# A change to a kernel

A Trainium2 kernel in Tile. Each change is traced through the code before it is run; then its result is given, and at the end why.

## The inputs

From the reference program:

~~~python
D_MODEL = 1024
BATCH = 1
SEQ = 512
DEPTH = 2
HEAD_DIM = 64
ROPE_DIM = HEAD_DIM // 4
ROPE_THETA = 500000.0
NORM_EPS = 1e-6
NEG_INF = -1e30
FORCE_SCORE = 1e6
MOBA_HEADS = D_MODEL // (2 * HEAD_DIM)
MOBA_BLOCK = 256
MOBA_TOPK = 3
MOBA_QCHUNK = 32
DIFF_HEADS = D_MODEL // (4 * HEAD_DIM)
DIFF_VDIM = 2 * HEAD_DIM
DIFF_QCHUNK = 128
MOBA_W = MOBA_HEADS * HEAD_DIM
DIFF_QK_W = DIFF_HEADS * 2 * HEAD_DIM
DIFF_V_W = DIFF_HEADS * DIFF_VDIM
EVEN_IN = 3 * MOBA_W + 2 * DIFF_QK_W + DIFF_V_W
EVEN_MIX = MOBA_W + DIFF_V_W
NSA_HEADS = D_MODEL // HEAD_DIM
NSA_GROUP = 4
NSA_KV_HEADS = NSA_HEADS // NSA_GROUP
CMP_BLOCK = 32
CMP_STRIDE = 16
CMP_HIDDEN = 256
SLC_BLOCK = 64
SLC_TOPN = 16
WINDOW = 512
NSA_QCHUNK = 16
NSA_Q_W = NSA_HEADS * HEAD_DIM
NSA_KV_W = NSA_KV_HEADS * HEAD_DIM
ODD_IN = NSA_Q_W + 6 * NSA_KV_W + 3 * NSA_HEADS
ODD_MIX = NSA_Q_W
MOE_GROUPS = 4
MOE_PER_GROUP = 4
MOE_EXPERTS = MOE_GROUPS * MOE_PER_GROUP
MOE_TOPK = 2
MOE_FF = 256
def setup_inputs(seed: int = 0) -> dict:
    key = jax.random.key(seed)
    ks = jax.random.split(key, 28)
    D = D_MODEL
    def nrm(k, shape, std):
        return jax.random.normal(k, shape, jnp.float32) * std
    return {
        'x': nrm(ks[0], (BATCH, SEQ, D), 1.0),
        'c': nrm(ks[1], (BATCH, D), 1.0),
        'norm1_g': 1.0 + nrm(ks[2], (DEPTH, D), 0.02),
        'norm2_g': 1.0 + nrm(ks[3], (DEPTH, D), 0.02),
        'final_g': 1.0 + nrm(ks[4], (D,), 0.02),
        'ada_w': nrm(ks[5], (DEPTH, D, 6 * D), 0.5 * D ** -0.5),
        'ada_b': nrm(ks[6], (DEPTH, 6 * D), 0.02),
        'ev_w_in': nrm(ks[7], (N_EVEN, D, EVEN_IN), D ** -0.5),
        'ev_w_out': nrm(ks[8], (N_EVEN, EVEN_MIX, D), EVEN_MIX ** -0.5),
        'ev_lambda': nrm(ks[9], (N_EVEN, 4, HEAD_DIM), 0.1),
        'ev_subln_g': 1.0 + nrm(ks[10], (N_EVEN, DIFF_VDIM), 0.02),
        'od_w_in': nrm(ks[11], (N_ODD, D, ODD_IN), D ** -0.5),
        'od_w_out': nrm(ks[12], (N_ODD, ODD_MIX, D), ODD_MIX ** -0.5),
        'od_cmp_pos': nrm(ks[13], (N_ODD, 2, CMP_BLOCK, HEAD_DIM), 0.1),
        'od_cmp_w1': nrm(ks[14], (N_ODD, 2, CMP_BLOCK * HEAD_DIM, CMP_HIDDEN), (CMP_BLOCK * HEAD_DIM) ** -0.5),
        'od_cmp_b1': nrm(ks[15], (N_ODD, 2, CMP_HIDDEN), 0.01),
        'od_cmp_w2': nrm(ks[16], (N_ODD, 2, CMP_HIDDEN, HEAD_DIM), CMP_HIDDEN ** -0.5),
        'od_cmp_b2': nrm(ks[17], (N_ODD, 2, HEAD_DIM), 0.01),
        'moe_wg': nrm(ks[18], (DEPTH, D, MOE_GROUPS), D ** -0.5),
        'moe_bg': nrm(ks[19], (DEPTH, MOE_GROUPS), 0.01),
        'moe_we': nrm(ks[20], (DEPTH, D, MOE_EXPERTS), D ** -0.5),
        'moe_be': nrm(ks[21], (DEPTH, MOE_EXPERTS), 0.01),
        'moe_w_gate': nrm(ks[22], (DEPTH, MOE_EXPERTS, D, MOE_FF), D ** -0.5),
        'moe_w_up': nrm(ks[23], (DEPTH, MOE_EXPERTS, D, MOE_FF), D ** -0.5),
        'moe_w_down': nrm(ks[24], (DEPTH, MOE_EXPERTS, MOE_FF, D), MOE_FF ** -0.5),
    }
def setup_inputs(seed=0):
    import zlib
    import numpy as np
    out = dict(_drawn_inputs(seed))
    spreads = {}
    factors = {'norm1_g': 8.0,
     'norm2_g': 3.867,
     'final_g': 8.384,
     'ev_lambda': 8.0,
     'ev_subln_g': 8.0,
     'od_cmp_pos': 5.939,
     'od_cmp_b1': 8.0,
     'od_cmp_b2': 26.249,
     'moe_bg': 7.323,
     'moe_be': 8.0}
    for name, (base, spread) in spreads.items():
        noise = np.random.default_rng([zlib.crc32(name.encode()), seed]).standard_normal(out[name].shape)
        drawn = base * np.exp(spread * noise) if base else spread * noise
        out[name] = jnp.asarray(drawn.astype(out[name].dtype))
    for name, factor in factors.items():
        out[name] = (out[name] * factor).astype(out[name].dtype)
    return out
~~~

## The kernel

This version passes the check below. Parts that the changes do not touch are left out, as marked.

~~~python
import math
from contextlib import ExitStack, contextmanager
import concourse.bass as bass
import concourse.tile as tile
from concourse import mybir
from concourse.masks import make_identity
from concourse._compat import with_exitstack
F32 = mybir.dt.float32
F32R = mybir.dt.float32r
BF = mybir.dt.bfloat16
I32 = mybir.dt.int32
AF = mybir.ActivationFunctionType
ALU = mybir.AluOpType
AX = mybir.AxisListType
D = 1024
S = 512
NT = 4
KC = 8
EPS = 1e-6
NEXP = 16
FF = 256
CAP = 96
SLOT_TILES = NEXP * CAP // 128
# ... lines 24 to 29 stand in the diff
WB = 5
QO = (0, 1)
BGP = 0
SCP = 0
LAMBDA_INIT = 0.8 - 0.6 * math.exp(-0.3 * 0)
@with_exitstack
def hybrid_kernel(ctx: ExitStack, tc: tile.TileContext, A: dict, out: bass.AP, dbg=None):
    nc = tc.nc
    PSUM = bass.MemoryType.PSUM
    def mkpool(name, side="left"):
        return tc.tile_pool(name=name, bufs=1, side=side, reuse_waits="tile")
    cst = ctx.enter_context(mkpool("cst"))
    wp = ctx.enter_context(mkpool("wp"))
    dr = ctx.enter_context(tc.tile_pool(name="dr", bufs=1, space=bass.MemoryType.DRAM))
    pp = ctx.enter_context(tc.tile_pool(name="pp", bufs=1, space=PSUM))
    def ps(tag, dt=F32):
        return pp.tile([128, 512], dt, name="ps" + tag, tag=tag, bufs={"S": 3, "P": 2, "T": 2, "O": 1}[tag])
# ... lines 47 to 51 left out
    def dump(name, ap):
        if dbg is not None and name in dbg:
            nc.sync.dma_start(dbg[name], ap)
    X = cst.tile([128, NT, D], F32, name="X")
    x = [X[:, i, :] for i in range(NT)]
    wr = cst.tile([128, KC, 20], F32, name="wr")
    br = cst.tile([128, 20], F32, name="br")
    g1 = cst.tile([128, D], F32, name="g1")
    idw = wp.tile([128, 4, 256], F32, name="w", tag="w", bufs=WB)[:, 0, :128]
# ... lines 61 to 64 left out
    identb = cst.tile([128, 128], BF, name="identb")
    nc.gpsimd.tensor_copy(identb, ident)
    onesb = cst.tile([128, 1], BF, name="onesb")
# ... lines 68 to 70 left out
    def load_const(name, shape, dt=F32):
        o = cst.tile(shape, dt, name="c_" + name)
        def load(pool):
# ... lines 74 to 76 left out
            tc.keep_in_program_order(nc.scalar.dma_start(t, A[name]))
            if dt != F32:
                nc.vector.tensor_copy(o, t)
        late.append(load)
# ... lines 81 to 83 left out
    cmask = load_const("k_cmask", [128, 128], BF)
    zmask = load_const("k_zmask", [128, NT])
    tri = load_const("k_tri", [128, 128], BF)
    iotas = load_const("k_iota", [128, CAP], BF)
    cmpmT = load_const("k_cmpmaskT", [128, S], BF)
# ... lines 89 to 97 left out
    def evac(o, i, n, which=None):
        ca, cd = n / 1.2 + 60, n / 0.96 + 65
        if which == "a" or (which is None and load["a"] + ca <= load["d"] + cd):
# ... lines 101 to 104 left out
            nc.vector.tensor_copy(o, i)
    ct = cst.tile([128, KC], F32, name="ct")
    nc.sync.dma_start(ct, A["c"].rearrange("a (p k) -> p (a k)", k=KC))
    ce = cst.tile([128, KC], F32, name="ce")
    nc.scalar.activation(ce, ct, AF.Exp, scale=-1.0)
    nc.vector.tensor_scalar(ce, ce, 1.0, None, op0=ALU.add)
    nc.vector.reciprocal(ce, ce)
    cs = cst.tile([128, KC, 32], F32, name="cs")
    nc.gpsimd.memset(cs, 0.0)
# ... lines 114 to 119 stand in the diff
        if rows == "p":
            v = src.rearrange("(p k) c -> p k c", k=KC)
        else:
            v = src.rearrange("(k p) c -> p k c", p=128)
        nc.sync.dma_start(t[:, :, o:o + n], v[:, 4 * q:4 * q + 4, c0:c0 + n])
        return t
    def ada_half(l, part, c, pool, keep=None):
        p = ps("S")
        ts = []
        for q in range(2):
            ts.append(raw_piece(A["ada_w"][l], q, part * D + c * 256, 256))
        for q in QO:
            for k in range(4):
                nc.tensor.matmul(p[32 * k:32 * k + 32, :256], cs[:, 4 * q + k, :], ts[q][:, k, :],
                                 start=(q == QO[0]), stop=(q == QO[1]), tile_position=(0, 32 * k))
        if keep is not None:
# ... lines 136 to 140 left out
    def mod_col(l, part, name, rows="(p k) -> p k"):
        t4 = wp.tile([128, 4, KC], F32, name="mc4", tag="mc4", bufs=1)
        for j in range(4):
            nc.sync.dma_start(t4[:, j, :], modp[l][part][j].rearrange(rows, k=KC))
        b = wp.tile([128, KC], F32, name="mcb", tag="mcb", bufs=2)
        nc.sync.dma_start(b, A["ada_b"][l, part * D:(part + 1) * D].rearrange(rows, k=KC))
        o = cst.tile([128, KC], F32, name=name)
# ... lines 148 to 150 left out
    def mod_affine(l, sh, sc, g_ap, nm, rows="(p k) -> p k"):
        g = wp.tile([128, KC], F32, name="mcg", tag="mcg", bufs=1)
        nc.sync.dma_start(g, g_ap.rearrange(rows, k=KC))
        s = mod_col(l, sc, f"s{nm}", rows)
        nc.vector.scalar_tensor_tensor(s, s, 1.0, g, op0=ALU.add, op1=ALU.mult)
        return s, mod_col(l, sh, f"b{nm}", rows)
    def mod_store(l, part, i):
        o = mod_col(l, part, f"g{l}_{part}")
        nc.sync.dma_start(modg[l][i].rearrange("a (p k) -> p (a k)", k=KC), o)
    def rstd_of(ms, n, count, eps=None, out=None):
        r = wp.tile([128, 4], F32, name="rstd", tag="rstd", bufs=3)
        nh = wp.tile([128, 4], F32, name="nh", tag="nh", bufs=3)
        nc.gpsimd.memset(nh, -0.5)
        if eps is None:
# ... lines 165 to 167 left out
        if out is None:
# ... lines 169 to 171 left out
    def normed(xs, ns):
        for i in range(NT):
            ms = wp.tile([128, 1], F32, name="ms", tag="ms", bufs=4)
            nc.scalar.activation(ns[i], xs[i], AF.Square, accum_out=ms)
            r = rstd_of(ms, 1, D)
            if i % 2:
                nc.gpsimd.tensor_scalar(ns[i], xs[i], r[:, 0:1], 1.0, op0=ALU.mult, op1=ALU.mult)
            else:
                nc.vector.tensor_scalar(ns[i], xs[i], r[:, 0:1], None, op0=ALU.mult)
    def split(hi, lo, src, n, pool_lo=False):
        nc.scalar.copy(hi, src)
        e = nc.gpsimd if pool_lo else nc.vector
        e.tensor_tensor(lo, src, hi.bitcast(F32), op=ALU.subtract)
        cost(n / 1.2 + 93, 0 if pool_lo else n / 0.96 + 65)
    def feat(ns, s, b, hi, lo, pool, ks=range(KC), rows="p"):
        for k in ks:
            t = ps("T")
            for i in range(NT):
                nc.tensor.transpose(t[:, i * 128:(i + 1) * 128],
                                    ns[i][:, k::KC] if rows == "p" else ns[i][:, k * 128:(k + 1) * 128], ident)
            f = pool.tile([128, S], F32, name="ftmp", tag="raw", bufs=2)
            nc.vector.tensor_scalar(f, t, s[:, k:k + 1], b[:, k:k + 1], op0=ALU.mult, op1=ALU.add)
            split(hi[:, k, :], lo[:, k, :], f, S, pool_lo=(k % 2 == 1))
    def product(xh, xl, cols, consume, pool, rows="p", scale=None, qs=(0, 1), pk=4, banks=("P", "S"), by_rows=False):
        n = sum(c[2] for c in cols)
        per = 2 if n <= 256 and not by_rows else 1
        held = []
        pk, sk = (pk, 2) if n <= 256 else (2, 1)
        banks = [ps(banks[0]) for _ in range(2)] + [ps(banks[1]) for _ in range(NT // per - 2)]
        def row(i, k):
# ... lines 202 to 204 left out
            for v, (xx, ww) in enumerate(((xh, wh), (xl, wh), (xh, wl))):
# ... lines 206 to 208 left out
        for q in qs:
            for h in range(4 // pk):
                w = wp.tile([128, 1024], F32, name="w", tag="w", bufs=WB)[:, :pk * n]
                w = w.rearrange("p (k c) -> p k c", c=n)
                o = 0
                for src, c0, m in cols:
                    v = src.rearrange("(p k) c -> p k c", k=KC) if rows == "p" else \
                        src.rearrange("(k p) c -> p k c", p=128)
# ... lines 217 to 219 left out
                for k4 in range(pk):
                    if k4 % sk == 0:
                        w2 = w[:, k4:k4 + sk]
                        if scale is not None:
                            nc.vector.tensor_tensor(w2, w2, scale[:, None, :].to_broadcast([128, sk, n]), op=ALU.mult)
# ... lines 225 to 229 left out
                    held.append((wh[:, k4 % sk], wl[:, k4 % sk]))
# ... lines 231 to 242 left out
    class Background:
# ... lines 244 to 246 left out
        def add(self, gen):
            self.q.append(gen)
# ... lines 249 to 262 left out
    def run(gen):
        for _ in gen:
            pass
    class Attn:
        def __init__(self, pool, top, rows):
            self.pool, self.top, self.rows = pool, top, rows
            self.hi = pool.tile([128, KC, S], F32R, name="hTh", tag="hTh", bufs=1)
            self.lo = top.tile([128, KC, S], F32R, name="hTl", tag="hTl", bufs=1)
        def proj(self, cols, consume, **how):
            return product(self.hi, self.lo, cols, consume, self.top, rows=self.rows, **how)
# ... lines 273 to 285 left out
        def q_tile(self):
            return self.pool.tile([128, 4, S], F32R, name="qT", tag="qT", bufs=2)
        def k_tile(self):
            return self.pool.tile([128, 4, 2, S], F32R, name="kT", tag="kT", bufs=2)
        def q_chunk(self, w, c0, qT, **how):
            pool = self.pool
            def use(i, p):
                raw = self.top.tile([128, 4, 64], F32, name="raw", tag="raw", bufs=2)
                nc.scalar.activation(raw, p.rearrange("p (h d) -> p h d", h=4), AF.Copy, scale=0.125)
                cost(300)
                self.rope(raw, i, 4)
                st = pool.tile([128, 4, 128], F32R, name="qst", tag="st", bufs=2)
                split(st[:, :, 0:64], st[:, :, 64:128], raw, 256)
                t = ps("T", F32R)
                for h in range(4):
                    nc.tensor.transpose(t[:, h * 128:(h + 1) * 128], st[:, h, :], identr)
                evac(qT[:, :, i * 128:(i + 1) * 128], t.bitcast(F32).rearrange("p (h t) -> p h t", h=4), 512)
            return self.proj([(w, c0, 256)], use, **how)
        def k_chunk(self, w, c0, kT):
            pool = self.pool
            def use(i, p):
# ... lines 307 to 309 left out
                st = pool.tile([128, 4, 192], F32R, name="kst", tag="st", bufs=2)
# ... lines 311 to 320 left out
        def scores(self, qh, kh):
            pool = self.pool
            sm = pool.tile([128, NT], F32, name="sm", tag="sm", bufs=6)
            P = []
# ... lines 325 to 328 left out
                    bank = ps("S")
# ... lines 330 to 364 left out
        t = [pool.tile([128, 2, S], F32, name="oT", tag="nrm", bufs=4) for _ in range(4)]
        return [t[k // 2][:, k % 2, :] for k in range(8)]
    def even_attn(l, bp, ns, ada, mlp):
        with mkpool(f"at{l}") as pool, mkpool(f"top{l}") as top:
            at = Attn(pool, top, "k")
            w = A["ev_w_in"][0]
            groups = [(1536, 2048, 2560), (1792, 2304, 2816), (0, 512, 1024), (256, 768, 1280)]
# ... lines 372 to 377 left out
            ct_ = ps("O")
# ... lines 379 to 390 left out
                p = ps("O")
# ... lines 392 to 421 left out
            oT = alloc_o(bp)
# ... lines 423 to 442 left out
            def moba_pair(hh, qT, kT, v):
                heads = []
                for h in (hh % 4, hh % 4 + 1):
                    P, sm = at.scores(qT[:, h], kT[:, h])
# ... lines 447 to 453 left out
                    o = ps("O")
# ... lines 455 to 475 left out
                o = ps("O")
# ... lines 477 to 503 left out
            for gi in range(4):
                na = N_ADA[gi + 1] if gi < 3 else len(ada)
                if gi < 3:
                    nxt, gens = group_proj(gi + 1)
# ... lines 508 to 531 left out
    def odd_attn(l, bp, ns, ada, mlp):
        s1, b1 = mod_affine(l, 0, 1, A["norm1_g"][l], f"a{l}")
        with mkpool(f"at{l}") as pool, mkpool(f"top{l}") as top:
# ... lines 535 to 548 left out
            def use_c(a):
                def use(i, p):
# ... lines 551 to 559 left out
            def compress(a):
                posr = small([16, 2, 64], "posr")
                nc.sync.dma_start(posr, A["od_cmp_pos"][0, a].rearrange("(h l) d -> l h d", h=2))
                pt = ps("O")
# ... lines 564 to 574 left out
                hid = ps("S")
# ... lines 576 to 598 left out
                nc.scalar.activation(ht, ht, AF.Tanh, scale=math.sqrt(2.0 / math.pi))
                nc.vector.scalar_tensor_tensor(ht, ht, 1.0, hx, op0=ALU.add, op1=ALU.mult)
                nc.vector.tensor_scalar(ht, ht, 0.5, None, op0=ALU.mult)
                if a == 0:
                    w2 = small([128, 2, 2, 64], "w2")
                    b2 = small([128, 1], "b2k")
                    for v in range(2):
                        nc.sync.dma_start(w2[:, :, v, :], A["od_cmp_w2"][0, a].rearrange("(p o) d -> p o d", o=2))
                        nc.sync.dma_start(b2[64 * v:64 * v + 64], A["od_cmp_b2"][0, a].rearrange("(d a) -> d a", a=1))
                    kc = ps("O")
# ... lines 609 to 615 left out
                else:
                    w2 = small([128, 2, 2, 64], "w2")
                    nc.sync.dma_start(w2[:, :, 0, :], A["od_cmp_w2"][0, a].rearrange("(p o) d -> p o d", o=2))
                    b2 = small([128, 64], "b2v")
                    nc.sync.dma_start(b2, A["od_cmp_b2"][0, a:a + 1].to_broadcast([128, 64]))
# ... lines 621 to 623 left out
                    for g in range(4):
                        vc = ps("O")
# ... lines 626 to 634 left out
            oT = alloc_o(bp)
            ksT, kwT = at.k_tile(), at.k_tile()
            def use_vw(i, p):
                evac(vw[:, i, :], p[:, :256], 256)
                nc.scalar.activation(gt[:, i, :], p[:, 256:304], AF.Exp, scale=-1.0)
# ... lines 640 to 646 left out
            def cmp_probs(g, qT):
                st = ps("S")
                nc.tensor.matmul(st, identb, cmpmT, start=True, stop=False, skip_group_check=True)
                for v in range(2):
                    for h in range(4):
                        nc.tensor.matmul(st[32 * h:32 * h + 32, :], cmpK[:, v, g * 32:g * 32 + 32].bitcast(F32),
                                         qT[:, h, :].bitcast(F32), start=False, stop=(v == 1),
                                         skip_group_check=True, tile_position=(0, 32 * h))
                ss = top.tile([128, S], F32, name="ss", tag="raw", bufs=2)
                evac(ss, st, 512)
# ... lines 657 to 675 left out
                pcT = pool.tile([128, S], F32, name="pcT", tag="pcT", bufs=2)
# ... lines 677 to 679 left out
            def finish_last(*next_pair):
                if pend:
                    g, h0, b, heads, v, pcT = pend.pop()
                    if b == 0:
                        acc[0] = ps("O")
# ... lines 685 to 688 left out
                    if b == 1:
                        for h in (h0, h0 + 1):
                            r0 = 64 * (h % 2)
                            n0 = slice(32 * h, 32 * h + 32)
                            nc.tensor.matmul(o[r0:r0 + 64, :], cmpV[n0, g, :], pcT[n0, :], start=False, stop=True,
                                             tile_position=(32 * h, r0))
                        evac(oT[(g * 4 + h0) // 2], o, 512)
                if next_pair:
                    pend.append(next_pair)
            acc = [None]
            def group(g, qT, per):
                pcT = cmp_probs(g, qT)
                for h0 in (0, 2):
                    for b, (kT, v) in enumerate(((ksT, vs), (kwT, vw))):
                        heads = []
                        for h in (h0, h0 + 1):
                            P, sm = at.scores(qT[:, h], kT[:, g])
                            bg.step(per)
                            nc.vector.reciprocal(sm, sm)
                            nc.vector.tensor_tensor(sm, sm, g3[:, :, g * 4 + h, 1 + b], op=ALU.mult)
                            at.normalise(P, sm)
                            heads.append(P)
# ... lines 711 to 713 left out
            for g in range(4):
                if g < 3:
                    nq = at.q_tile()
                    na = -(-len(ada) // (3 - g))
                    extra = [ada_units([ada.pop(0)], top) for _ in range(na)]
# ... lines 719 to 721 left out
                else:
                    mlp.prepare()
                    bg.add(out_half(l, A["od_w_out"][0], 0, oT, pool, "hTh", top))
# ... lines 725 to 731 left out
            for k in range(8):
                dump(f"oT{l}_{k}", oT[k])
            run(out_half(l, A["od_w_out"][0], 1, oT, top, "hTl", top, mlp))
    def out_half(l, w, half, oT, pool, tag, top, rt=None):
        o2 = pool.tile([128, 2, 4, S], F32R, name="o2", tag=tag, bufs=1)
        for k in range(4):
            split(o2[:, 0, k], o2[:, 1, k], oT[4 * half + k], S, pool_lo=(k % 2 == 1))
            yield
        for c in range(4):
            cc = slice(c * 256, (c + 1) * 256)
            def use(i, p):
# ... lines 743 to 746 left out
            last = rt is not None and c == 3
            for _ in product(o2[:, 0], o2[:, 1], [(w, c * 256, 256)], use, top, rows="k", scale=g1[:, cc],
                             qs=(half,), by_rows=last):
                yield
            if rt is not None:
# ... lines 752 to 758 left out
    def mixed(gens, extra, each=12):
        m, n = each * len(gens), len(extra)
        done = i = 0
        for g in gens:
            for _ in g:
                i += 1
                yield
                while done < n and done * m < i * n:
                    done += 1
                    for _ in extra.pop(0):
                        yield
        while extra:
            for _ in extra.pop(0):
                yield
    Lg = cst.tile([128, NT, 20], F32, name="L")
    place = cst.tile([128, NT, 5, 4], F32, name="place")
    goh = cst.tile([128, NT, 4], BF, name="goh")
    emb = cst.tile([128, NT, NEXP], BF, name="emb")
    rs4 = cst.tile([128, NT], F32, name="rs4")
    def chosen(a, at_most, op, rows=slice(0, NT)):
        n = rows.stop - rows.start
# ... lines 780 to 796 stand in the diff
            self.nD = dr.tile([S, D], F32, name=f"nD{l}")
            self.yD = dr.tile([2 * S, D], F32, name=f"yD{l}")
        def prepare(self):
            l = self.l
            nc.sync.dma_start(g1, modg[l][0].to_broadcast([128, D]))
            self.s2, self.b2 = mod_affine(l, 3, 4, A["norm2_g"][l], f"m{l}")
            sn, bn = mod_affine(l, 3, 4, A["norm2_g"][l], f"n{l}", "(k p) -> p k")
            nc.sync.dma_start(wr[:, :, 0:4], A["moe_wg"][l].rearrange("(k p) c -> p k c", k=KC))
            nc.sync.dma_start(wr[:, :, 4:20], A["moe_we"][l].rearrange("(k p) c -> p k c", k=KC))
            nc.sync.dma_start(br[:, 0:4], A["moe_bg"][l:l + 1].to_broadcast([128, 4]))
            nc.sync.dma_start(br[:, 4:20], A["moe_be"][l:l + 1].to_broadcast([128, 16]))
            p = ps("O")
            for k in range(KC):
                nc.tensor.matmul(p[:, :20], bn[:, k:k + 1].to_broadcast([128, 128]), wr[:, k, :],
                                 start=(k == 0), stop=(k == KC - 1))
            nc.vector.tensor_tensor(br, p[:, :20], br, op=ALU.add)
            nc.vector.tensor_tensor(wr, wr, sn[:, :, None].to_broadcast([128, KC, 20]), op=ALU.mult)
            self.msp = cst.tile([128, NT, 4], F32, name=f"msp{l}")
        def columns(self, c, pool):
            cc = slice(c * 256, (c + 1) * 256)
            nc.scalar.dma_start(self.nD.rearrange("(i p) c -> p i c", p=128)[:, :, cc], X[:, :, cc])
            if c == 3:
                return
            if c == 0:
                self.lp = ps("S")
            for i in range(NT):
                self.squares(i, c)
            for k in (2 * c, 2 * c + 1):
# ... lines 825 to 827 left out
                xr = pool.tile([128, S], F32, name="xr", tag="raw", bufs=2)
# ... lines 829 to 832 left out
        def squares(self, i, c):
            jk = ps("O")[:, :256]
            nc.scalar.activation(jk, x[i][:, c * 256:(c + 1) * 256], AF.Square, accum_out=self.msp[:, i, c:c + 1])
        def last(self, i, pool):
# ... lines 837 to 849 left out
            ms = wp.tile([128, 2], F32, name="ms2", tag="ms", bufs=4)
            nc.vector.tensor_reduce(ms, self.msp[:, two], axis=AX.X, op=ALU.add)
            r = rstd_of(ms, 2, D, out=rs4[:, two])
# ... lines 853 to 867 left out
    def moe(l, m):
        s2, b2, nD, yD = m.s2, m.b2, m.nD, m.yD
        W = {}
        with mkpool(f"mx{l}") as mp, mkpool(f"moe{l}", "right") as fp:
            def weights(e):
                if e not in W and e < NEXP:
                    W[e] = expert_weights(mp, l, e)
                return W.get(e)
            def sm(shape, name, dt=F32):
                return fp.tile(shape, dt, name=name)
            L, rs = Lg, rs4
            dump(f"L{l}", L)
            xg = [sm([128, D], f"xg{j}") for j in range(3)]
            for j in range(3):
                nc.gpsimd.memset(xg[j], 0.0)
# ... lines 883 to 889 left out
            eb = sm([128, NT, NEXP], "eb")
            chosen(eb, 1.0, ALU.is_equal)
            cod = sm([128, NT, NEXP, 2, 2], "cod", BF)
            nc.gpsimd.tensor_copy(cod, codes0[:, :, None, :, :].to_broadcast([128, NT, NEXP, 2, 2]))
            nc.vector.tensor_tensor(cod[:, :, :, 1, 0], eb, codes0[:, :, 1:2, 0].to_broadcast([128, NT, NEXP]), op=ALU.add)
            rsp, rsr = sm([128, NT, 3], "rsp", BF), sm([128, NT], "rsr")
            nc.gpsimd.tensor_copy(rsp[:, :, 0], rs[:, :NT])
            for q in (1, 2):
                nc.gpsimd.tensor_tensor(rsr, rs[:, :NT] if q == 1 else rsr, rsp[:, :, q - 1], op=ALU.subtract)
                nc.gpsimd.tensor_copy(rsp[:, :, q], rsr)
            rm = sm([128, NT, NEXP], "rm")
            nc.vector.scalar_tensor_tensor(rm, rk[:, 0:64].rearrange("p (i e) -> p i e", i=NT), 1.0, emb,
                                           op0=ALU.add, op1=ALU.mult)
            def indices(tb, ix, seg):
                e = tb.shape[1]
                t4 = fp.tile([128, 4, 2, 2], F32, name="t4", tag="t4", bufs=2)
                nc.vector.tensor_tensor(t4[:, :e], tb, seg[:, :, None, None].to_broadcast([128, e, 2, 2]), op=ALU.mult)
# ... lines 907 to 914 stand in the diff
                for k4 in range(4):
                    k = kk * 4 + k4
                    if kk:
                        nc.scalar.activation(xT[:, k, :], t[:, k4 * 128:(k4 + 1) * 128], AF.Identity,
                                             scale=s2[:, k:k + 1], bias=b2[:, k:k + 1])
# ... lines 920 to 929 stand in the diff
                        k = kk * 4 + k4
# ... lines 931 to 946 stand in the diff
                sT = fp.tile([128, 2, 128], F32, name="sT", tag="sT", bufs=2)
                nc.scalar.copy(sT, t[:, 0:256].rearrange("p (q s) -> p q s", q=2))
                ye = fp.tile([128, D], F32, name="ye", tag="ye", bufs=2)
# ... lines 950 to 959 stand in the diff
                        use(c, y)
                return ye
            def scatter(ye, ix):
                return nc.gpsimd.indirect_dma_start(out=yD[:, :],
                                                    out_offset=bass.IndirectOffsetOnAxis(ap=ix, axis=0),
                                                    in_=ye, in_offset=None, bounds_check=2 * S - 1, oob_is_err=False)
            OH, IX, RSL = {}, {}, {}
            PIECES = {0: ((0, 0, 0, 96), (1, 0, 96, 32)), 1: ((1, 32, 0, 64), (2, 0, 64, 64)),
                      2: ((2, 64, 0, 32), (3, 0, 32, 96))}
            SPAN = {0: (0, 2), 1: (1, 3), 2: (2, 4)}
            def place_tile(t):
                b, j = t // 3, t % 3
                OH[t] = fp.tile([128, NT, 128], BF, name="oh", tag="oh", bufs=5)
                for e, s0, o, n in PIECES[j]:
                    nc.vector.tensor_tensor(OH[t][:, :, o:o + n],
                                            rm[:, :, 4 * b + e:4 * b + e + 1].to_broadcast([128, NT, n]),
                                            iotas[:, None, s0:s0 + n].to_broadcast([128, NT, n]), op=ALU.is_equal)
                lo, hi = SPAN[j]
                cd = cod[:, :, 4 * b + lo:4 * b + hi]
                tb = ps("P" if t == 1 else "O")
                for i in range(NT):
                    nc.tensor.matmul(tb[:, 0:8], OH[t][:, i, :], cd[:, i].rearrange("p e c a -> p (e c a)"),
                                     start=(i == 0), stop=False, skip_group_check=True)
                    nc.tensor.matmul(tb[:, 8:11], OH[t][:, i, :], rsp[:, i, :], start=False, stop=(i == NT - 1),
                                     skip_group_check=True)
                IX[t] = sm([128, 2], f"ix{t}", I32)
                indices(tb[:, 0:8].rearrange("p (e c a) -> p e c a", e=2, c=2), IX[t], segm[:, j, lo:hi])
# ... lines 987 to 993 stand in the diff
                    nc.vector.tensor_scalar(oh0[:, i, o:o + n], iotas[:, s0:s0 + n], rm[:, i, e:e + 1], rs[:, i:i + 1],
                                            op0=ALU.is_equal, op1=ALU.mult)
            xT0 = fp.tile([128, KC, 128], F32, name="xT", tag="xT", bufs=2)
            for kk in range(2):
                t = ps("T")
                for k in range(4 * kk, 4 * kk + 4):
                    for i in range(NT):
                        nc.tensor.matmul(t[:, k % 4 * 128:(k % 4 + 1) * 128], x[i][:, k::KC], oh0[:, i, :],
                                         start=(i == 0), stop=(i == NT - 1))
                affine(t, xT0, kk)
            for t in range(4):
                place_tile(t)
            ea = sm([128, NT, NEXP], "ea")
            chosen(ea, 0.0, ALU.is_equal)
            gm = sm([128, NT, 5], "gm")
            L54 = L.rearrange("p i (b j) -> p i b j", j=4)
            nc.vector.tensor_reduce(gm, L54, axis=AX.X, op=ALU.max)
            ge = sm([128, NT, 4], "ge")
            nc.vector.tensor_tensor(ge, L[:, :, 0:4], gm[:, :, 0:1].to_broadcast([128, NT, 4]), op=ALU.subtract)
            nc.scalar.activation(ge, ge, AF.Exp)
            gw = sm([128, NT], "gw")
# ... lines 1015 to 1017 left out
            wv, wt = sm([128, NT, NEXP], "wv"), sm([128, NT, NEXP], "wt")
            m12 = sm([128, 2, NT], "m12")
            for q, o in enumerate((ea, eb)):
                nc.vector.tensor_tensor(wv, le, o, op=ALU.mult)
                nc.vector.tensor_reduce(m12[:, q], wv, axis=AX.X, op=ALU.add)
            e2 = sm([128, NT], "e2")
            nc.vector.tensor_tensor(e2, m12[:, 1], m12[:, 0], op=ALU.subtract)
            nc.scalar.activation(e2, e2, AF.Exp)
            w1 = sm([128, NT], "w1")
# ... lines 1027 to 1029 left out
            w2 = sm([128, NT], "w2")
            nc.vector.tensor_tensor(w2, w1, e2, op=ALU.mult)
            nc.vector.tensor_tensor(wv, ea, w1[:, :, None].to_broadcast([128, NT, NEXP]), op=ALU.mult)
            nc.vector.tensor_tensor(wt, eb, w2[:, :, None].to_broadcast([128, NT, NEXP]), op=ALU.mult)
            nc.vector.tensor_tensor(wv, wv, wt, op=ALU.add)
            wc = sm([128, NT, NEXP, 3], "wc", BF)
# ... lines 1036 to 1039 left out
            cmax = sm([128, 1], "cmax")
            nc.vector.tensor_reduce(cmax, rk[:, 64:80], axis=AX.X, op=ALU.max)
            cmaxi = sm([128, 1], "cmaxi", I32)
            nc.vector.tensor_copy(cmaxi, cmax)
            cnti = sm([128, NEXP], "cnti", I32)
            nc.vector.tensor_copy(cnti, rk[:, 64:80])
            g2 = g1
            nc.sync.dma_start(g2, modg[l][1].to_broadcast([128, D]))
            def slot_weight(tb, seg, tag="sw", bufs=3):
                e = tb.shape[1]
                t4 = fp.tile([128, 4, 3], F32, name="t5", tag="t5", bufs=2)
                nc.vector.tensor_tensor(t4[:, :e], tb, seg[:, :, None].to_broadcast([128, e, 3]), op=ALU.mult)
                o = fp.tile([128, 1], F32, name="sw", tag=tag, bufs=bufs)
                nc.vector.tensor_reduce(o, t4[:, :e], axis=AX.XY, op=ALU.add)
                return o
            def tile_weight(t, tag="sw", bufs=3):
                b, j = t // 3, t % 3
                lo, hi = SPAN[j]
                cd = wc[:, :, 4 * b + lo:4 * b + hi]
                tb = ps("O")
                for i in range(NT):
                    nc.tensor.matmul(tb[:, 0:6], OH[t][:, i, :], cd[:, i].rearrange("p e c -> p (e c)"),
                                     start=(i == 0), stop=(i == NT - 1))
                return slot_weight(tb[:, 0:6].rearrange("p (e c) -> p e c", e=2), segm[:, j, lo:hi], tag, bufs)
            tail = SLOT_TILES - 2
            scat = []
            def apart(st):
                for o in scat:
                    tc.declare_no_dep(st.ins, o.ins, reason="distinct rows")
# ... lines 1069 to 1097 stand in the diff
                nc.vector.memset(oh, 0.0)
                nc.vector.tensor_tensor(oh[:, :, 0:CAP], rr.to_broadcast([128, NT, CAP]),
                                        iotas[:, None, :CAP].to_broadcast([128, NT, CAP]), op=ALU.is_equal)
                tb = ps("O")
                for i in range(NT):
                    nc.tensor.matmul(tb[:, 0:4], oh[:, i, :],
                                     cod[:, i, bass.ds(e, 1)].rearrange("p e c a -> p (e c a)"),
                                     start=(i == 0), stop=False, skip_group_check=True)
                    nc.tensor.matmul(tb[:, 4:7], oh[:, i, :], rsp[:, i, :], start=False, stop=(i == NT - 1),
                                     skip_group_check=True)
                ix = fp.tile([128, 2], I32, name="ixr", tag="ixr", bufs=2)
                one = ones1[:, 0:1]
                indices(tb[:, 0:4].rearrange("p (e c a) -> p e c a", e=1, c=2), ix, one)
                rl = fp.tile([128, 1], F32, name="rl", tag="rl", bufs=2)
                nc.vector.tensor_reduce(rl, tb[:, 4:7], axis=AX.X, op=ALU.add)
                tb = ps("O")
                for i in range(NT):
                    nc.tensor.matmul(tb[:, 0:3], oh[:, i, :],
# ... lines 1116 to 1132 stand in the diff
                    split(y2[:, 0], y2[:, 1], y, 512)
                    for i in range(NT):
                        p = ps("T")
                        for v in range(2):
                            nc.tensor.matmul(p, oT[:, i * 128:(i + 1) * 128], y2[:, v], start=(v == 0), stop=(v == 1))
# ... lines 1138 to 1155 stand in the diff
    bp = bctx[0].__enter__()
    ns = [bp.tile([128, D], F32, name="nrm", tag="nrm", bufs=4) for _ in range(NT)]
    ada = [(0, p, c) for p in (2, 4, 3, 5) for c in range(4)]
    ada += [(1, p, c) for p in (1, 0) for c in range(4)]
    mlp = [Moe(l) for l in range(2)]
    even_attn(0, bp, ns, ada, mlp[0])
    bctx[0].__exit__(None, None, None)
    for i in range(NT):
        dump(f"xa0_{i}", x[i])
    mlp[0].run()
    bp = bctx[1].__enter__()
    ns = [bp.tile([128, D], F32, name="nrm", tag="nrm", bufs=4) for _ in range(NT)]
# ... lines 1168 to 1173 left out
    with mkpool("fin", "right") as pool:
        fg = pool.tile([128, D], F32, name="fg")
        nc.sync.dma_start(fg, A["final_g"].rearrange("(a d) -> a d", a=1).to_broadcast([128, D]))
        ns = [pool.tile([128, D], F32, name=f"fn{i}") for i in range(NT)]
# ... lines 1178 to 1181 left out
_INS = ['x', 'c', 'norm1_g', 'norm2_g', 'final_g', 'ada_w', 'ada_b', 'ev_w_in', 'ev_w_out', 'ev_lambda',
        'ev_subln_g', 'od_w_in', 'od_w_out', 'od_cmp_pos', 'od_cmp_w1', 'od_cmp_b1', 'od_cmp_w2',
        'od_cmp_b2', 'moe_wg', 'moe_bg', 'moe_we', 'moe_be', 'moe_w_gate', 'moe_w_up', 'moe_w_down']
def shape_constants():
    import numpy as np
    f = np.float32
    pos = np.arange(S, dtype=f)
# ... lines 1189 to 1197 left out
    q = np.arange(S)
# ... lines 1199 to 1203 left out
    k["k_iota"] = np.tile(p.astype(f)[None, :CAP] + 1, (128, 1))
# ... lines 1205 to 1213 left out
    g = (128 * np.arange(3)[None, :] + p[:, None]) // CAP
    k["k_seg"] = (g[:, :, None] == np.arange(4)[None, None, :]).astype(f)
    return k
def kernel(**inputs):
# ... lines 1218 to 1230 left out
    out = nc.dram_tensor("out_0_dram", (1, S, D), F32, kind="ExternalOutput").ap()
# ... lines 1232 to 1235 left out
~~~

## The check

Each version is built for the chip and then run in the instruction-level simulator with its race detector on. The run must end, and the outputs must be finite and agree with the reference within bounds. A version can fail by a data race, a semaphore race, a deadlock, NaN or inf, wrong values, a read of memory that it has not written, or a refusal by the build. The simulator fills memory that was never written with NaN and refuses most reads of bytes that still belong to an earlier tile. Tile gives a tile its slot at its first write; tiles of one tag take their slots in the order in which the code first writes them, while other ready work may be reordered; a deadlock over slots is found when the kernel is built. The race detector takes semaphore waits and drains, with what follows from them, as order. Queue order serves between TensorE's matmuls and transposes, except in the row-tile case below; on another engine it does not order a compute instruction's write after an earlier compute instruction's read, whatever the distance. It also counts as data races, when nothing orders them, two engines on one PSUM bank and 32-partition quadrant, reads included; two matmuls from different row tiles of one tiling mode into one bank and quadrant; and two Pool instructions in which different Q7 cores both read or both write the same 16 partitions, the cores being counted from each operand's start partition. A wait on an engine's compute instruction covers its earlier compute instructions. Most reads of SBUF or PSUM bytes last written under another tensor's name are refused, padding included.

## Change 1, to the kernel above

~~~diff
--- before.py
+++ after.py
@@ -24,6 +24,9 @@
 BIG = 8192.0
 N_ADA = (4, 10, 10, 0)
 PER = 3
+IF_AT = 5
+TAIL_AT = 8
+DNB = 4
 PER1 = 3
 BG3 = 70
 BG31 = 70
@@ -114,6 +117,8 @@
     nc.vector.tensor_tensor(cs[:, :, 0:1], ct[:, :, None], ce[:, :, None], op=ALU.mult)
     modp = [[dr.tile([4, D], F32, name=f"modp{l}_{p}") for p in range(6)] for l in range(2)]
     modg = [[dr.tile([1, D], F32, name=f"modg{l}_{p}") for p in range(2)] for l in range(2)]
+    def raw_tile():
+        return wp.tile([128, 4, 256], F32, name="w", tag="w", bufs=WB)
     def raw_piece(src, q, c0, n, o=0, t=None, rows="p"):
         if t is None:
             t = wp.tile([128, 4, 256], F32, name="w", tag="w", bufs=WB)
@@ -780,17 +785,14 @@
         nc.vector.scalar_tensor_tensor(a[:, rows].rearrange("p i (g j) -> p i g j", g=4), place[:, rows, 1:5, :],
                                        at_most, goh[:, rows, :, None].to_broadcast([128, n, 4, 4]), op0=op,
                                        op1=ALU.mult)
-    def expert_weights(pool, l, e, gu=None, dn=None):
-        wg_, wu_, wd_ = ((A[n][l, e] if isinstance(e, int) else
-                          A[n][l, bass.ds(e, 1)].rearrange("o a b -> (o a) b"))
-                         for n in ("moe_w_gate", "moe_w_up", "moe_w_down"))
-        if gu is None:
-            gu = pool.tile([128, 2, KC, FF], F32, name="gu", tag="gu", bufs=4)
-            dn = pool.tile([128, 2, D], F32, name="dn", tag="dn", bufs=3)
+    def expert_weights(pool, l, e):
+        wg_, wu_, wd_ = (A[n][l, e] for n in ("moe_w_gate", "moe_w_up", "moe_w_down"))
+        gu = pool.tile([128, 2, KC, FF], F32, name="gu", tag="gu", bufs=4)
+        dn = pool.tile([128, 2, D], F32, name="dn", tag="dn", bufs=DNB)
         nc.sync.dma_start(gu[:, 0], wg_.rearrange("(p k) f -> p k f", k=KC))
         nc.sync.dma_start(gu[:, 1], wu_.rearrange("(p k) f -> p k f", k=KC))
         nc.sync.dma_start(dn, wd_.rearrange("(p j) c -> p j c", j=2))
-        return gu, dn
+        return lambda k: gu[:, :, k, :], lambda f, c: dn[:, f, c * 512:(c + 1) * 512]
     class Moe:
         def __init__(self, l):
             self.l = l
@@ -907,8 +909,8 @@
                 t2 = fp.tile([128, 2], F32, name="t2", tag="t2", bufs=2)
                 nc.vector.tensor_reduce(t2, t4[:, :e].rearrange("p e c a -> p c e a"), axis=AX.XY, op=ALU.add)
                 nc.vector.tensor_scalar(ix, t2, BIG, None, op0=ALU.add)
-            def gather(ix, j):
-                nc.gpsimd.indirect_dma_start(out=xg[j], out_offset=None, in_=nD[:, :],
+            def gather(ix, to):
+                nc.gpsimd.indirect_dma_start(out=to, out_offset=None, in_=nD[:, :],
                                              in_offset=bass.IndirectOffsetOnAxis(ap=ix, axis=0),
                                              bounds_check=S - 1, oob_is_err=False)
             def affine(t, xT, kk):
@@ -920,10 +922,10 @@
                     else:
                         nc.vector.tensor_scalar(xT[:, k, :], t[:, k4 * 128:(k4 + 1) * 128], s2[:, k:k + 1],
                                                 b2[:, k:k + 1], op0=ALU.mult, op1=ALU.add)
-            def rows_T(j, rsl, tag="xT", bufs=2):
+            def rows_T(rows, rsl):
                 xs = fp.tile([128, D], F32, name="xs", tag="xs", bufs=1)
-                nc.scalar.activation(xs, xg[j], AF.Copy, scale=rsl)
-                xT = fp.tile([128, KC, 128], F32, name="xT", tag=tag, bufs=bufs)
+                nc.scalar.activation(xs, rows, AF.Copy, scale=rsl)
+                xT = fp.tile([128, KC, 128], F32, name="xT", tag="xT", bufs=2)
                 for kk in range(2):
                     t = ps("T")
                     for k4 in range(4):
@@ -931,16 +933,18 @@
                         nc.tensor.transpose(t[:, k4 * 128:(k4 + 1) * 128], xs[:, k::KC], ident)
                     affine(t, xT, kk)
                 return xT
-            def ffn(xT, groups, wcol, use):
+            def up(xT, groups):
                 hp = ps("S")
                 for k in range(KC):
-                    for q, (gu, dn) in enumerate(groups):
+                    for q, (gu, _) in enumerate(groups):
                         c = slice(32 * q, 32 * q + 32)
-                        nc.tensor.matmul(hp[c], xT[:, k, c], gu[:, :, k, :], start=(k == 0), stop=(k == KC - 1),
+                        nc.tensor.matmul(hp[c], xT[:, k, c], gu(k), start=(k == 0), stop=(k == KC - 1),
                                          tile_position=(0, 32 * q))
                 sg = fp.tile([128, FF], F32, name="sg", tag="sg", bufs=2)
                 nc.scalar.activation(sg, hp[:, 0:FF], AF.Silu)
                 nc.vector.tensor_tensor(sg, sg, hp[:, FF:2 * FF], op=ALU.mult)
+                return sg
+            def down(sg, groups, wcol, use):
                 t = ps("T")
                 for q in range(2):
                     nc.tensor.transpose(t[:, q * 128:(q + 1) * 128], sg[:, q::2], ident)
@@ -950,10 +954,10 @@
                 for c in range(2):
                     yp = ps("P")
                     for f in range(2):
-                        for q, (gu, dn) in enumerate(groups):
+                        for q, (_, dn) in enumerate(groups):
                             g = slice(32 * q, 32 * q + 32)
-                            nc.tensor.matmul(yp[g], sT[:, f, g], dn[:, f, c * 512:(c + 1) * 512], start=(f == 0),
-                                             stop=(f == 1), tile_position=(0, 32 * q))
+                            nc.tensor.matmul(yp[g], sT[:, f, g], dn(f, c), start=(f == 0), stop=(f == 1),
+                                             tile_position=(0, 32 * q))
                     y = ye[:, c * 512:(c + 1) * 512]
                     nc.vector.scalar_tensor_tensor(y, yp, wcol, g2[:, c * 512:(c + 1) * 512], op0=ALU.mult, op1=ALU.mult)
                     if use is not None:
@@ -987,7 +991,7 @@
                 RSL[t] = sm([128, 1], f"rsl{t}")
                 nc.vector.tensor_reduce(RSL[t], tb[:, 8:11], axis=AX.X, op=ALU.add)
                 if 0 < t < 4:
-                    gather(IX[t][:, 0:1], t % 3)
+                    gather(IX[t][:, 0:1], xg[t % 3])
             oh0 = fp.tile([128, NT, 128], F32, name="oh0", tag="xs", bufs=1)
             for i in range(NT):
                 for e, s0, o, n in PIECES[0]:
@@ -1069,29 +1073,7 @@
                 scat.append(st)
             def groups(t):
                 return [weights((4 * t + q) // 3) for q in range(4)]
-            for t in range(tail):
-                sw = tile_weight(t)
-                st = scatter(ffn(rows_T(t % 3, RSL[t]) if t else xT0, groups(t), sw, None), IX[t][:, 1:2])
-                apart(st)
-                if 0 < t < SLOT_TILES - 3:
-                    place_tile(t + 3)
-                    gather(IX[t + 3][:, 0:1], t % 3)
-            sws, ots = [], []
-            none = fp.tile([128, D], F32, name="ye", tag="ye", bufs=2)
-            nc.gpsimd.memset(none, 0.0)
-            for t in (tail, tail + 1):
-                apart(scatter(none, IX[t][:, 1:2]))
-                sws.append(tile_weight(t, "swl", 2))
-                groups(t)
-                ot = pp.tile([128, 512], BF, name="psO", tag="O", bufs=1)
-                for i in range(NT):
-                    nc.tensor.transpose(ot[:, i * 128:(i + 1) * 128], OH[t][:, i, :], identb)
-                ots.append(sm([128, S], f"oT{t}", F32R))
-                nc.vector.tensor_copy(ots[-1], ot)
-            xT = rows_T(tail % 3, RSL[tail], "xTl", 1)
-            T0 = mp.tile([128, 2, KC, FF], F32, name="gu", tag="gu", bufs=4)
-            T1 = mp.tile([128, 2, D], F32, name="dnf")
-            def overflow(e, r, gu, dn):
+            def overflow(e, r):
                 rr = fp.tile([128, NT, 1], F32, name="rr", tag="rr", bufs=2)
                 nc.vector.tensor_scalar(rr, rm[:, :, bass.ds(e, 1)], -float(CAP * r), None, op0=ALU.add)
                 oh = fp.tile([128, NT, 128], BF, name="oh", tag="oh", bufs=5)
@@ -1116,17 +1098,61 @@
                                      wc[:, i, bass.ds(e, 1)].rearrange("p e c -> p (e c)"),
                                      start=(i == 0), stop=(i == NT - 1))
                 w = slot_weight(tb[:, 0:3].rearrange("p (e c) -> p e c", e=1), one)
-                gather(ix[:, 0:1], 0)
-                scatter(ffn(rows_T(0, rl), [(gu, dn)] * 4, w, None), ix[:, 1:2])
-            rv = nc.values_load(cmaxi[0:1, 0:1], min_val=0, max_val=S)
-            with tc.If(rv > CAP):
-                with tc.For_i(0, NEXP, 1) as e:
-                    re = nc.values_load(cnti[0:1, bass.ds(e, 1)], min_val=0, max_val=S)
-                    with tc.If(re > CAP):
-                        gu, dn = expert_weights(mp, l, e, T0, T1)
+                xo = fp.tile([128, D], F32, name="xo", tag="xo", bufs=1)
+                nc.vector.memset(xo, 0.0)
+                gather(ix[:, 0:1], xo)
+                src = [A[n][l, bass.ds(e, 1)].rearrange("o a b -> (o a) b")
+                       for n in ("moe_w_gate", "moe_w_up", "moe_w_down")]
+                pieces = []
+                for h in range(4):
+                    p = raw_tile()
+                    for j in range(2):
+                        v = src[j].rearrange("(p k) f -> p k f", k=KC)[:, 2 * h:2 * h + 2, :]
+                        nc.sync.dma_start(p.rearrange("p (j k) f -> p j k f", j=2)[:, j], v)
+                    pieces.append(p.rearrange("p (j k) f -> p j k f", j=2))
+                every = [(lambda k: pieces[k // 2][:, :, k % 2, :], None)] * 4
+                sg = up(rows_T(xo, rl), every)
+                ds = {}
+                def dn(f, c):
+                    if c not in ds:
+                        ds[c] = raw_tile().rearrange("p a b -> p (a b)").rearrange("p (f c) -> p f c", f=2)
+                        nc.sync.dma_start(ds[c], src[2].rearrange("(p j) c -> p j c", j=2)[:, :, c * 512:(c + 1) * 512])
+                    return ds[c][:, f]
+                scatter(down(sg, [(None, dn)] * 4, w, None), ix[:, 1:2])
+            def overflows():
+                rv = nc.values_load(cmaxi[0:1, 0:1], min_val=0, max_val=S)
+                with tc.If(rv > CAP):
+                    with tc.For_i(0, NEXP, 1) as e:
+                        re = nc.values_load(cnti[0:1, bass.ds(e, 1)], min_val=0, max_val=S)
                         for r in range(1, -(-S // CAP)):
                             with tc.If(re > CAP * r):
-                                overflow(e, r, gu, dn)
+                                overflow(e, r)
+            sws, ots = [], []
+            def prepare_tail():
+                none = fp.tile([128, D], F32, name="ye", tag="ye", bufs=2)
+                nc.gpsimd.memset(none, 0.0)
+                for t in (tail, tail + 1):
+                    apart(scatter(none, IX[t][:, 1:2]))
+                    sws.append(tile_weight(t, "swl", 2))
+                    ot = pp.tile([128, 512], BF, name="psO", tag="O", bufs=1)
+                    for i in range(NT):
+                        nc.tensor.transpose(ot[:, i * 128:(i + 1) * 128], OH[t][:, i, :], identb)
+                    ots.append(sm([128, S], f"oT{t}", F32R))
+                    nc.vector.tensor_copy(ots[-1], ot)
+            sg = up(xT0, groups(0))
+            for t in range(tail):
+                if t == TAIL_AT:
+                    prepare_tail()
+                sw = tile_weight(t)
+                nxt = up(rows_T(xg[(t + 1) % 3], RSL[t + 1]), groups(t + 1))
+                st = scatter(down(sg, groups(t), sw, None), IX[t][:, 1:2])
+                apart(st)
+                sg = nxt
+                if t + 4 < SLOT_TILES:
+                    place_tile(t + 4)
+                    gather(IX[t + 4][:, 0:1], xg[(t + 4) % 3])
+                if t == IF_AT:
+                    overflows()
             def combine(oT):
                 def use(c, y):
                     y2 = fp.tile([128, 2, 512], F32R, name="y2", tag="y2", bufs=2)
@@ -1138,18 +1164,18 @@
                         cc = slice(c * 512, (c + 1) * 512)
                         nc.vector.tensor_tensor(x[i][:, cc], p, x[i][:, cc], op=ALU.add)
                 return use
-            yts = [T0[:, 0].rearrange("p (a k) f -> p a (k f)", a=2), T0[:, 1].rearrange("p (a k) f -> p a (k f)", a=2),
-                   T1, T0[:, 0].rearrange("p (a k) f -> p a (k f)", a=2)]
             def add_rows(i):
-                y = yts[i]
-                nc.sync.dma_start(y, yD[i * 256:(i + 1) * 256, :].rearrange("(p a) c -> p a c", a=2))
-                nc.gpsimd.tensor_tensor(y[:, 0], y[:, 0], y[:, 1], op=ALU.add)
-                tc.keep_in_program_order(nc.vector.tensor_tensor(x[i], x[i], y[:, 0], op=ALU.add))
-            ffn(xT, groups(tail), sws[0], combine(ots[0]))
-            xT = rows_T((tail + 1) % 3, RSL[tail + 1])
+                y = [raw_tile().rearrange("p a b -> p (a b)") for _ in range(2)]
+                rows = yD[i * 256:(i + 1) * 256, :].rearrange("(p a) c -> p a c", a=2)
+                for a in range(2):
+                    nc.sync.dma_start(y[a], rows[:, a])
+                nc.gpsimd.tensor_tensor(y[0], y[0], y[1], op=ALU.add)
+                tc.keep_in_program_order(nc.vector.tensor_tensor(x[i], x[i], y[0], op=ALU.add))
+            nxt = up(rows_T(xg[(tail + 1) % 3], RSL[tail + 1]), groups(tail + 1))
+            down(sg, groups(tail), sws[0], combine(ots[0]))
             for i in range(NT):
                 add_rows(i)
-            ffn(xT, groups(tail + 1), sws[1], combine(ots[1]))
+            down(nxt, groups(tail + 1), sws[1], combine(ots[1]))
             for i in range(NT):
                 dump(f"x{l}_{i}", x[i])
     bctx = [mkpool(f"bp{l}", "right") for l in range(2)]
~~~

### Trace

1. Hunks in order.
- Constants: `IF_AT = 5`, `TAIL_AT = 8`, `DNB = 4`.
- `raw_tile`: a [128,4,256] fp32 tile of tag "w" (`WB = 5`) in `wp`.
- `expert_weights`: static expert only, "dn" bufs 3 to 4, returns slicing lambdas.
- `gather` takes a destination AP; `rows_T` takes a source AP, always tag "xT" (2).
- `ffn` splits into `up` (PSUM "S", tag "sg", 2) and `down` (PSUM "T", "P", tags "sT", "ye").
- `place_tile` passes `xg[t % 3]`.
- The old main loop, tail block, `T0`, `T1`, "xTl" go.
- `overflow` gains "xo" and six "w" tiles; `overflows` wraps the `If`/`For_i`; `prepare_tail`; a new pipelined loop with the `If` after trip 5.
- `add_rows` uses two "w" tiles per row block; the tail uses `up`/`down`.

2. Constants. `SLOT_TILES = 16*96//128 = 12`, `tail = 10`, the loop runs t = 0..9. `groups(t)` takes experts `(4t+q)//3`: t=0 {0,1}, 1 {1,2}, 2 {2,3}, 3 {4,5}, 4 {5,6}, 5 {6,7}, 6 {8,9}, 7 {9,10}, 8 {10,11}, 9 {12,13}, 10 {13,14}, 11 {14,15}.

3. `xg` rotation. Before the loop tiles 1, 2, 3 are gathered into xg1, xg2, xg0. Trip t reads `xg[(t+1)%3]` in `rows_T`, then gathers tile t+4 into `xg[(t+4)%3]`, the same buffer, after the read. Trip 0 reads xg1 (tile 1), refills with tile 4; trip 3 reads xg1 (tile 4). Trip 7 gathers tile 11 into xg2; trip 9 reads xg1 (tile 10, gathered in trip 6); the tail reads `xg[11%3]` = xg2. Each read sees its own tile, and `overflow` now uses `xo`, leaving xg0 intact mid-loop.

4. Tags "gu" (4) and "dn" (4). Up(t+1) is written before down(t). Trip 2: `groups(3)` loads dn4, dn5 while dn2, dn3 await down(2): four live; dn4 takes dn0's slot (free after down(0)), dn5 dn1's (free after down(1)). Trip 5: dn8, dn9 take the slots of dn4 (down(3)) and dn5 (down(4)). Trip 8: dn12, dn13 take those of dn8, dn9 (down(6), down(7)). Tail: dn15 takes dn11's, free after down(8). Four suffice exactly. gu e+4 waits on up of an earlier trip only. No cycle.

5. Tag "oh" (5) without the `If`. `OH[t]` is freed by `tile_weight(t)`, except 10 and 11, read in `prepare_tail`. At the end of trip t, OH[t+1..t+4] are live: four. At trip 8, `prepare_tail` reads OH10, OH11, placed in trips 6 and 7, so they exist; live are 8, 9, 10, 11.

6. The `If` after trip 5: which slots are held across it? "oh": OH6..OH9, four; overflow's `oh` takes the fifth and is released after its second matmul group. "sg": `sg = nxt` (tile 6) holds one; overflow's `up` takes the other, freed by down(5). "xT": both consumed by earlier `up` calls. "ye": ye4, ye5 have their scatters before the block. PSUM "S": `hp` is consumed into `sg` inside `up`; "O" (1) is released after each `tb` reduce; "sw" (3): sw5 is done. "w": the router and earlier projections are finished. Nothing in the body needs a slot whose holder is released only after the block.

7. Tag "w" inside `overflow`: four `pieces` plus `ds[0]`, `ds[1]` make six on five slots. `ds[0]` takes the fifth; `ds[1]` waits for `pieces[0]`, last read by `up` at k = 0, 1, which depends on nothing in `down`. Resolves.

8. Overflow weight layout. `p` as "p j k f" with j=2, k=2: `[:, j]` is [128,2,256], source `[:, 2h:2h+2, :]` matches. `pieces[k//2][:, :, k%2, :]` gives [128,2,256] gate then up, 512 columns, one bank, as `gu[:, :, k, :]` did. `ds[c]` is [128,2,512], source `(p j) c` columns c*512.., read as `ds[c][:, f]`. All 1024 words of each tile are written before reading. The lambda closes over `pieces` correctly; `dn` is cached per c. The dropped inner `If(re > CAP)` is covered by r=1. DMAs with `bass.ds(e,1)` on the sync queue now sit within the `r` blocks, at the same nesting depth as before (three levels).

9. `xo`: `nc.vector.memset(xo, 0.0)` precedes the gather, so out-of-bound slots read zeros under its own name. Memset and gather touch one tile, so Tile orders them. The `If` body runs only if an expert exceeds 96 tokens; the mean load is 1024/16 = 64, so entry is possible and was traced above.

10. `yD` ordering. `apart` declares no dependency among scatters in `scat`. The overflow scatter is not passed to `apart`, so it is ordered after scatters 0..5, and scatters 6..9 and the `none` scatters keep a tracked edge to it. Do rows collide? Overflow slots are ranks above 96, rows of token-choice pairs no tile holds. The `none` scatters zero rows of tiles 10, 11, distinct from those of tiles 8, 9 scattered later. `add_rows` reads `yD` with no exemption, so it follows all scatters. Every pair row is written by some scatter, as the index path is unchanged.

11. "ye" in trip 8: `none` is written first, then ye8, ye9. `none` takes ye6's slot; ye8 takes ye7's; ye9 takes `none`'s after its two scatters, which need IX10, IX11, ready since trips 6, 7. Tail `down` tiles take ye8's and ye9's slots. The Pool memset of `none` is followed by Pool-issued DMAs reading it; Tile places the semaphore on that read-after-write.

12. "swl" (2) holds `sws` until the tail; `ots` names `oT10`, `oT11` are distinct tags. `tile_weight(8)` after `prepare_tail` reuses "O" once `tensor_copy(ots[-1], ot)` is done. Tail "sg": tile 10 and tile 11 live together, two slots; sg11 takes sg9's, freed by down(9).

13. `add_rows`: two "w" tiles per i, eight on five slots. The fifth tile (i=2, a=0) takes the last free slot; the sixth waits on y0 of i=0, released by the Vector add to `x[0]`, which follows `combine(ots[0])` only. `keep_in_program_order` keeps adds in i order; no add waits on a later one. Rows `(p a)` and the sum are unchanged. Both tiles are fully written.

14. Space, per partition. `mp`: before gu 64 KiB + dn 24 + `dnf` 8 = 96; after 64 + 32 = 96. `fp`: "xTl" 4 KiB removed, "xo" 4 KiB added. Net zero.

15. Weighing. No printed line gives a certain fault. The tight points are the exact four "dn" slots, the single free "oh" and "sg" slot across the `If`, and scheduling work around a mid-loop conditional with tiles live across it, where a slot deadlock at build is the most likely failure. The riskiest new access is overflow's `oh` allocation inside the block; it is closed by `bufs=5` against OH6..OH9, with `tile_weight(5)` freeing OH5 earlier. The forecast is a pass.

Verdict before the run: it passes the check (chance of passing: 66 in 100).

### Result

The version deadlocked.

~~~text
DeadlockException: Deadlock detected!
Tile mcg_11102 (needed by I-11103, InstDMACopy from kernel.py::158) is waiting for a slot of tag 'mcg' (without tag= or offset=, a tile's tag is its name) of pool 'wp' (bufs=1); all of that tag's slots are held by mcg_11079.
Tile mcb_11086 (needed by I-11087, InstDMACopy from kernel.py::151) is waiting for a slot of tag 'mcb' (without tag= or offset=, a tile's tag is its name) of pool 'wp' (bufs=2); all of that tag's slots are held by mcb_10860, mcb_9141.
Tile nh_7202 (needed by I-7203, InstMemset from kernel.py::168) is waiting for a slot of tag 'nh' (without tag= or offset=, a tile's tag is its name) of pool 'wp' (bufs=3); all of that tag's slots are held by nh_7178, nh_7186, nh_7194.
Tile gu_6782 (needed by I-6784, InstDMACopy from kernel.py::792) is waiting for a slot of tag 'gu' (without tag= or offset=, a tile's tag is its name) of pool 'mx0' (bufs=4); all of that tag's slots are held by gu_5632, gu_6491, gu_6614, gu_6777.
Tile dn_6778 (needed by I-6781, InstDMACopy from kernel.py::794) is waiting for a slot of tag 'dn' (without tag= or offset=, a tile's tag is its name) of pool 'mx0' (bufs=4); all of that tag's slots are held by dn_5628, dn_5633, dn_6492, dn_6615.
Tile oh_5769 (needed by I-5739, BassTileConditionalBlock from kernel.py::1124) is waiting for a slot of tag 'oh' (without tag= or offset=, a tile's tag is its name) of pool 'moe0' (bufs=5); only 4 of that tag's slots are held (by oh_5328, oh_5451, oh_5574, oh_5702), but this control-flow block can't start until as many are free as its body uses.
If the tiles on a line above must be live at the same time, raise bufs= for their tag or give some of them another tag.
  line 1258, in kernel: with _tile.TileContext(nc, schedule_with_timeline_sim=True) as tc:
~~~

## Trying a fix

The `BassTileConditionalBlock` line names `oh_5769`: tag "oh" has 5 slots, only 4 are held, yet the block cannot start, so its body counts for more than the one left. `overflows()` now runs after trip 5, when `OH[6]` to `OH[9]` are placed and are read only by `tile_weight` in later trips. The body holds five `overflow` calls, r = 1 to 5, each with an "oh" tile. The line `if t == IF_AT:` set this off; formerly the block followed all of them. The "gu", "dn", "nh" and "mc" waits likely follow. Tag "sg" has the same slip: `nxt` of tile 6 keeps one of two slots. The body needs tags that nothing holds across it; "xs" is free there, and needs no space, unlike more buffers.

~~~diff
--- before.py
+++ after.py
@@ -934,5 +934,5 @@
                     affine(t, xT, kk)
                 return xT
-            def up(xT, groups):
+            def up(xT, groups, tag="sg", bufs=2):
                 hp = ps("S")
                 for k in range(KC):
@@ -941,5 +941,5 @@
                         nc.tensor.matmul(hp[c], xT[:, k, c], gu(k), start=(k == 0), stop=(k == KC - 1),
                                          tile_position=(0, 32 * q))
-                sg = fp.tile([128, FF], F32, name="sg", tag="sg", bufs=2)
+                sg = fp.tile([128, FF], F32, name="sg", tag=tag, bufs=bufs)
                 nc.scalar.activation(sg, hp[:, 0:FF], AF.Silu)
                 nc.vector.tensor_tensor(sg, sg, hp[:, FF:2 * FF], op=ALU.mult)
@@ -1077,5 +1077,5 @@
                 rr = fp.tile([128, NT, 1], F32, name="rr", tag="rr", bufs=2)
                 nc.vector.tensor_scalar(rr, rm[:, :, bass.ds(e, 1)], -float(CAP * r), None, op0=ALU.add)
-                oh = fp.tile([128, NT, 128], BF, name="oh", tag="oh", bufs=5)
+                oh = fp.tile([128, NT, 128], BF, name="oh", tag="xs", bufs=1)
                 nc.vector.memset(oh, 0.0)
                 nc.vector.tensor_tensor(oh[:, :, 0:CAP], rr.to_broadcast([128, NT, CAP]),
@@ -1112,5 +1112,5 @@
                     pieces.append(p.rearrange("p (j k) f -> p j k f", j=2))
                 every = [(lambda k: pieces[k // 2][:, :, k % 2, :], None)] * 4
-                sg = up(rows_T(xo, rl), every)
+                sg = up(rows_T(xo, rl), every, "xs", 1)
                 ds = {}
                 def dn(f, c):
~~~

The body no longer asks for "oh" or "sg". Its `oh`, `xs` and `sg` share the single "xs" slot in turn: the index matmuls finish before `xs` is scaled, and its transposes before `sg` is written. All fit in its 4 KiB, so no space is added. The risk is another tag held across the block, perhaps "w" through a left-out line, or a fault hidden behind the deadlock. A pass is more likely than not. Chance of passing: 76 in 100.

The patched version passed the check.

The run confirms that this build orders without the deadlock and passes the check; the patched version was not run on a chip. It does not show whether "sg" alone would deadlock, since both tags changed together. The patch cures the fault and keeps the block after trip 5. It gives up some freedom: inside `overflow`, `oh`, `xs` and `sg` now wait in turn for one slot, where they had three tags.

## Why change 1 failed

The deciding rule comes from the message: a control-flow block "can't start until as many are free as its body uses". What the body draws from a tag must be free at entry, and a tile whose last reader has to follow the block cannot make room. Before the change, the block stood after every reader of `OH`, and the `xT` held across it had its own tag, "xTl".

On a chip. The build stops while the instructions are being ordered, so no program exists and nothing reaches a chip.

The trace in hindsight. Step 6 went wrong: "overflow's `oh` takes the fifth and is released after its second matmul group." It counted the four holders correctly but assumed that the block can start with one slot free, since its tiles take slots one at a time, as in straight-line code. The same assumption closed "sg": "overflow's `up` takes the other". The removed line `xT = rows_T(tail % 3, RSL[tail], "xTl", 1)` gave a tile held across the block a private tag, which pointed at this constraint; step 14 treated it only as space. Step 15 named `oh` as the riskiest access, then closed it with the same count. The patched version moves both tiles to a tag that nothing holds at entry.

A smaller slip is in step 13: `y[1]` of i=0 is released first, by the Pool add, so the sixth "w" tile likely need not wait on `y[0]`.

To carry over. When a `tc.If` or `tc.For_i` block moves into a pipelined loop, list each tag its body allocates, take the slots that the body's tiles use over unrolled Python loops, never more than the tag's `bufs`, and compare with the slots free at entry. Tiles may share a slot in turn inside the body: the patched body writes fifteen "xs" tiles on one slot and passes. A tag shared with a tile released only after the block can deadlock at build even with one slot free.
